# A change to a kernel

A Trainium2 kernel in raw Bass. Each change is traced through the code before it is run; then its result is given, and at the end why.

## The inputs

From the reference program:

~~~python
D_MODEL = 1024
BATCH = 1
SEQ = 512
DEPTH = 1
CHUNK = 64
Q_BLOCK = 128
N_MEM = 256
MIX_WIDTH = D_MODEL
FOX_WIDTH = MIX_WIDTH // 2
HGRN_WIDTH = MIX_WIDTH - FOX_WIDTH
FOX_HEAD_DIM = 64
FOX_HEADS = FOX_WIDTH // FOX_HEAD_DIM
HGRN_KEY_DIM = 128
HGRN_HEADS = HGRN_WIDTH // HGRN_KEY_DIM
HGRN_VAL_DIM = HGRN_WIDTH // HGRN_HEADS
X_HEADS = 4
X_HEAD_DIM = D_MODEL // X_HEADS
D_FF = 4 * D_MODEL
EPS = 1e-6
SPLITS = (FOX_WIDTH, FOX_WIDTH, FOX_WIDTH, FOX_HEADS, HGRN_WIDTH, HGRN_WIDTH, HGRN_WIDTH, HGRN_WIDTH)
IN_COLS = sum(SPLITS)
DEPTH_2 = 2
GRID_W = 64
POOL_WINDOWS = (2, 4, 8, 16)
N_POOL_GROUPS = 4
POOL_GROUP_DIM = D_MODEL // 8
POOL_DIM = N_POOL_GROUPS * POOL_GROUP_DIM
ATT_HEADS = 8
ATT_KV_HEADS = 2
ATT_HEAD_DIM = D_MODEL // 16
ATT_Q_DIM = ATT_HEADS * ATT_HEAD_DIM
ATT_KV_DIM = ATT_KV_HEADS * ATT_HEAD_DIM
ROPE_THETA = 10000.0
EVEN_IN_DIM = POOL_DIM + ATT_Q_DIM + 2 * ATT_KV_DIM
EVEN_MIX_DIM = POOL_DIM + ATT_Q_DIM
MLSTM_HEADS = 8
CONV_K = 5
def setup_inputs(seed=0):
    out = dict(first_inputs(seed))
    for name, value in second_inputs(seed + 1).items():
        if name != "x":
            out[name + "_2"] = value
    return out
def setup_inputs(seed=0):
    import zlib
    import numpy as np
    out = dict(_drawn_inputs(seed))
    spreads = {}
    factors = {'norm_mix_g': 3.332,
     'hgrn_lb_logits': 8.0,
     'hgrn_norm_g': 6.187,
     'norm_x_g': 8.0,
     'norm_mem_g': 8.0,
     'norm_ff_g': 2.985,
     'ev_b_pool_2': 6.106,
     'ev_q_gain_2': 8.0,
     'ev_k_gain_2': 8.0,
     'od_conv_b_2': 25.502}
    for name, (base, spread) in spreads.items():
        noise = np.random.default_rng([zlib.crc32(name.encode()), seed]).standard_normal(out[name].shape)
        drawn = base * np.exp(spread * noise) if base else spread * noise
        out[name] = __import__('jax').numpy.asarray(drawn.astype(out[name].dtype))
    for name, factor in factors.items():
        out[name] = (out[name] * factor).astype(out[name].dtype)
    return out
~~~

## The kernel

This version passes the check below. Parts that the changes do not touch are left out, as marked.

~~~python
from contextlib import ExitStack
import numpy as np
import concourse.bass as bass
from concourse import mybir
F32 = mybir.dt.float32
F32R = mybir.dt.float32r
BF16 = mybir.dt.bfloat16
U32 = mybir.dt.uint32
ALU = mybir.AluOpType
ACT = mybir.ActivationFunctionType
AX = mybir.AxisListType.X
P = 128
D = 1024
S = 512
KC = D // P
TB = S // P
# ... lines 17 to 21 left out
FOX_H, FOX_D = 8, 64
HG_H = 4
# ... lines 24 to 32 left out
V_MIX, V_X, V_MEM, V_FF, V_FINAL, V_LB, V_HG, V_C, V_BPOOL, V_SPOOL, V_CW, V_CB, V_QG, V_KG = (
    0, 8, 16, 24, 32, 40, 48, 49, 57, 61, 65, 105, 113, 114)
V_ROWS = 115
def plan():
    units = []
    def add(w, k0, kc, c0, cols, blocks=2):
        units.append((w, k0, kc, c0, cols, blocks))
    at = {}
    def stage(name):
        at[name] = (len(units), sum(u[5] for u in units))
    stage("in")
# ... lines 44 to 50 stand in the diff
        add("w_out", 0, KC, c0, UC)
    stage("xkv")
    for c0 in range(0, 2 * D, UC):
        add("w_xkv", 0, KC, c0, UC)
    stage("xq")
    for c0 in range(0, D, UC):
        add("w_xq", 0, KC, c0, UC)
    stage("xo")
    for c0 in range(0, D, UC):
# ... lines 60 to 62 left out
        for c0 in range(g * D, (g + 1) * D, UC):
            add("w1", 0, KC, c0, UC)
        for c0 in range(0, D, UC):
            add("w2", g * KC, KC, c0, UC)
    stage("ev_in")
    for c0 in (1024, 512, 768, 0, 256):
        add("ev_w_in_2", 0, KC, c0, UC)
    stage("ev_out")
    for c0 in range(0, D, UC):
# ... lines 72 to 92 left out
UNITS, AT = plan()
N_UNITS = len(UNITS)
BLOCK0 = [sum(u[5] for u in UNITS[:n]) for n in range(N_UNITS + 1)]
BY_ACT = [u[0].startswith("ffn_w1") for u in UNITS for _ in range(u[5])]
TAKEN = [sum(not x for x in BY_ACT[:b]) for b in range(len(BY_ACT) + 1)]
SILUS = [sum(x for x in BY_ACT[:b]) for b in range(len(BY_ACT) + 1)]
FOX_UNIT = 7
FOX_FILL = (BLOCK0[FOX_UNIT], BLOCK0[AT["out"][0]])
V_FILL = (BLOCK0[AT["od_in"][0] + 10], BLOCK0[AT["od_in"][0] + 13])
def bank(b):
    if FOX_FILL[0] <= b < FOX_FILL[1]:
        return 2 + b % 2
    return 4 + b % 2 if V_FILL[0] <= b < V_FILL[1] else b % 4
# ... lines 106 to 149 left out
def bass_block_pair(nc, a, out):
    BASE = 16512
    top = [0]
    def place(name, shape, dt, offset=None):
        size = int(np.prod(shape[1:])) * (2 if dt == BF16 else 4)
        if offset is None:
            offset = top[0]
            top[0] += -(-size // 32) * 32
        return nc.alloc_sbuf_tensor_at(name, shape, dt, offset=BASE + offset), offset
# ... lines 159 to 164 left out
    uH, UHOFF = place("uH", [P, KC, S], F32R)
    uL, ULOFF = place("uL", [P, KC, S], F32R)
# ... lines 167 to 174 left out
    T, TOFF = [], []
# ... lines 176 to 179 left out
    R, ROFF = [], []
# ... lines 181 to 184 left out
    sq, SQOFF = [], []
    for i in range(2):
        t, o = place(f"sq{i}", [P, S], F32)
        sq.append(t)
        SQOFF.append(o)
    ssum, SSOFF = place("ssum", [P, S], F32)
    gsum, GSOFF = place("gsum", [P, S], F32)
    AR = top[0]
    assert BASE + AR + 57600 <= 229344, AR
    ident = cst[:, C_IDENT, :]
    ones = cst[:, C_ONES, :]
# ... lines 196 to 214 left out
    nt1 = small[:, 172:176]
    nt2 = small[:, 176:180]
    hnt = adab[:, 0:64]
    gm = small[:, 160:168]
# ... lines 219 to 226 stand in the diff
    gi = place("gi", [P, TB, 512], F32, AR + 40960)[0]
    gg = place("gg", [P, HG_H, S], F32, AR + 49152)[0]
# ... lines 229 to 241 stand in the diff
    at_ = [place(f"at{i}", [P, TB, P], F32, HN + 12288 + 2048 * i)[0] for i in range(2)]
    qb = place("qb", [P, S], F32, HN + 16384)[0]
    kd = place("kd", [P, S], F32, HN + 18432)[0]
    eb = place("eb", [P, S], F32, HN + 20480)[0]
# ... lines 246 to 252 stand in the diff
    xk = place("xk", [P, KC, M_MEM], F32, AR + 16384)[0]
    xv = place("xv", [P, 2, D], F32, AR + 24576)[0]
    xq = place("xq", [P, KC, S], F32, AR + 32768)[0]
    mdump = place("mdump", [P, D], F32, HN)[0]
    xdump = place("xdump", [P, D], F32, AR + 20480)[0]
    mT = [place(f"mT{i}", [P, M_MEM], F32, ROFF[i])[0] for i in range(2)]
    adaw = [place(f"adaw{i}", [P, KC, UC], F32, AR + 8192 * i)[0] for i in range(ADA_RING)]
    adacc = [place(f"adacc{i}", [P, UC], F32, AR + 8192 * ADA_RING + 1024 * i)[0] for i in range(2)]
    pu = place("pu", [P, 4, S + 24], F32, AR)[0]
    evq = place("evq", [P, 5, S], F32, AR + 8704)[0]
    evv = place("evv", [P, TB, P], F32, AR + 18944)[0]
    evf = R[0]
    kdup = place("kdup", [P, 2, S], F32, AR + 20992)[0]
    cosb = place("cosb", [P, S], F32, AR + 25088)[0]
    sinb = place("sinb", [P, S], F32, AR + 27136)[0]
    icnt = place("icnt", [P, 4, S], F32, AR + 29184)[0]
    gs = place("gs", [P, 5, S], F32, UHOFF)[0]
    wpool = place("wpool", [P, 4, P], F32, AR + 37376)[0]
    pw = [place(f"pw{i}", [P, S + 24], F32, AR + 39424 + 2176 * i)[0] for i in range(2)]
    pd = place("pd", [P, 4, S], F32, AR + 43776)[0]
    cz = place("cz", [P, KC, S + 4], F32, AR)[0]
    hs = place("hs", [P, TB, D], F32, AR)[0]
    vx = place("vx", [P, TB, ML_H, ML_V + 1], F32, AR + 16512)[0]
    mo = place("mo", [P, TB, D], F32, AR + 33024)[0]
    hgain = place("hgain", [P, D], F32, AR + 49408)[0]
    wt = []
    for i in range(4):
        offset = [ULOFF + 5120 * i] * TB
# ... lines 281 to 288 left out
    irow = place("irow", [64, S], F32, TOFF[1])[0]
    lrow = place("lrow", [64, S], F32, ROFF[0])[0]
    Frow = place("Frow", [64, S], F32, ROFF[1])[0]
    Mrow = place("Mrow", [64, S], F32, SQOFF[0])[0]
    erow = place("erow", [64, S], F32, SQOFF[1])[0]
# ... lines 294 to 297 left out
    otok = place("otok", [P, TB, D], F32, AR)[0]
# ... lines 299 to 302 left out
    with ExitStack() as ctx:
        ps = [ctx.enter_context(nc.psum_tensor(f"ps{i}", [P, S], F32)) for i in range(8)]
        def sem(name):
            return ctx.enter_context(nc.semaphore(name))
        raw_in = [sem(f"raw_in{i}") for i in range(2)]
        w_hi, w_lo = sem("w_hi"), sem("w_lo")
        blk_done = sem("blk_done")
        blk_taken = sem("blk_taken")
        op_t, op_hi, op_lo = sem("op_t"), sem("op_hi"), sem("op_lo")
        sq_done, sq_added, sum_done, root_done, inv_done, bc_done = (
            sem("sq_done"), sem("sq_added"), sem("sum_done"), sem("root_done"), sem("inv_done"), sem("bc_done"))
        cst_in, x_in, vec_in, vec_tr, vec_cols = sem("cst_in"), [sem(f"x_in{i}") for i in range(TB)], sem("vec_in"), sem("vec_tr"), sem("vec_cols")
        x_tr, x_cols = sem("x_tr"), sem("x_cols")
        setup, setup_d = sem("setup"), sem("setup_d")
        dstep = sem("dstep")
        astep = sem("astep")
# ... lines 319 to 325 stand in the diff
        h_d, h_e, h_q, h_k, h_pl, h_at = sem("h_d"), sem("h_e"), sem("h_q"), sem("h_k"), sem("h_pl"), sem("h_at")
        h_eb, h_qb, h_kd, h_kt, h_kts, h_sp, h_st, h_o, h_os = (
            sem("h_eb"), sem("h_qb"), sem("h_kd"), sem("h_kt"), sem("h_kts"), sem("h_sp"), sem("h_st"), sem("h_o"), sem("h_os"))
        h_sq, h_sum, h_rs, h_t, h_inv, h_bc = sem("h_sq"), sem("h_sum"), sem("h_rs"), sem("h_t"), sem("h_inv"), sem("h_bc")
        mem_in, m_root, m_n, m_tr, m_t = sem("mem_in"), sem("m_root"), sem("m_n"), sem("m_tr"), sem("m_t")
        ada_in = [sem(f"ada_in{i}") for i in range(ADA_RING)]
        ada_step = sem("ada_step")
        ada_acc, ada_mm, mod_done = sem("ada_acc"), sem("ada_mm"), sem("mod_done")
        relu_done, silu_done = sem("relu_done"), sem("silu_done")
        e_ms, e_root, e_inv = sem("e_ms"), sem("e_root"), sem("e_inv")
        v_tr, v_row = sem("v_tr"), sem("v_row")
        ev_in, g_sq, g_sum, g_rs, g_n, g_rot, g_roped, g_dup, g_kd = (
            sem("ev_c_in"), sem("g_sq"), sem("g_sum"), sem("g_rs"), sem("g_n"), sem("g_rot"), sem("g_roped"), sem("g_dup"), sem("g_kd"))
        p_done, p_mm = sem("p_done"), sem("p_mm")
        gain_in, c_pad, c_y, c_silu, o_sig = sem("gain_in"), sem("c_pad"), sem("c_y"), sem("c_silu"), sem("o_sig")
        r_g, r_sel, r_i, r_abs, r_ln, r_rows, r_em, r_tr, r_cols = (
            sem("r_g"), sem("r_sel"), sem("r_i"), sem("r_abs"), sem("r_ln"), sem("r_rows"), sem("r_em"), sem("r_tr"), sem("r_cols"))
        mrow_out, bc_in = sem("mrow_out"), [sem(f"bc_in{i}") for i in range(BC_RING)]
        l_qk, l_w, l_a, l_wm, l_o, l_h = sem("l_qk"), sem("l_w"), sem("l_a"), sem("l_wm"), sem("l_o"), sem("l_h")
        n_sq, n_sum, n_rs, n_inv, n_h, n_tr, n_g = (
            sem("n_sq"), sem("n_sum"), sem("n_rs"), sem("n_inv"), sem("n_h"), sem("n_tr"), sem("n_g"))
        o_tr, o_cp, o_out = sem("o_tr"), sem("o_cp"), sem("o_out")
# ... lines 348 to 356 left out
        def _(sp):
# ... lines 358 to 368 left out
            rows = [("norm_mix_g", V_MIX, 8), ("norm_x_g", V_X, 8), ("norm_mem_g", V_MEM, 8), ("norm_ff_g", V_FF, 8),
# ... lines 370 to 380 left out
            for name, r0 in (("ev_q_gain_2", V_QG), ("ev_k_gain_2", V_KG)):
                for half in range(2):
                    sp.dma_start(vrow[r0:r0 + 1, half * 64:half * 64 + 64], a[name][0:1, :]).then_inc(vec_in, 16)
# ... lines 384 to 386 left out
            def gates_everywhere(h):
                if h >= 2:
                    sp.wait_ge(mx_done, TB * (h - 1))
                sp.dma_start(fbc[h % 2][:], frows[h:h + 1, :].to_broadcast([P, S])).then_inc(f_bc[h % 2], 16)
            loads(0, FOX_UNIT + 2)
            sp.wait_ge(f_rows, 1)
            sp.dma_start(frows, frow[0][:]).then_inc(f_out, 16)
# ... lines 394 to 428 left out
            sp.dma_start(icnt[:], a["icount"].rearrange("(o g) t -> o g t", o=1).to_broadcast([P, 4, S])).then_inc(ev_in, 16)
# ... lines 430 to 447 left out
            sp.dma_start(hgain[:], a["od_head_gain_2"].rearrange("o h v -> o (h v)").to_broadcast([P, D])).then_inc(gain_in, 16)
# ... lines 449 to 454 left out
            for s in range(2 * ML_H):
# ... lines 456 to 459 left out
                sp.dma_start(bcr[s % BC_RING][:], mrows[row:row + 1, :].to_broadcast([P, S])).then_inc(bc_in[s % BC_RING], 16)
# ... lines 461 to 469 left out
        def _(pool):
            def low(n, value=None):
                _, _, kc, _, c, _ = UNITS[n]
                pool.wait_ge(w_hi, (n if value is None else value) + 1)
                for k0, k1 in ((0, kc // 2), (kc // 2, kc)):
                    nc.gpsimd.tensor_tensor(wL[n % 2][:, k0:k1, 0:c], raw[n % 2][:, k0:k1, 0:c],
                                            wH[n % 2][:, k0:k1, 0:c].bitcast(F32), ALU.subtract).then_inc(w_lo, 1)
# ... lines 477 to 484 left out
            for h in range(HG_H):
                for l, L in enumerate(HG_LEVELS):
                    pool.wait_ge(h_e, v + 1)
                    z = early(dd[v % HG_RING][:], L)
                    nc.gpsimd.tensor_tensor(z, early(gk[:, h, :], L), z, ALU.mult).then_inc(h_k, 1)
                    v += 1
                    if l == 3:
# ... lines 492 to 494 left out
                        nc.gpsimd.tensor_tensor(kd[:], gk[:, h, :], ed[:], ALU.mult).then_inc(h_kd, 1)
# ... lines 496 to 509 left out
            for grp, w in enumerate(WINDOWS):
                pool.wait_ge(blk_taken, TAKEN[BLOCK0[AT["ev_in"][0]] + 7 + grp])
                src, half = pu[:, grp, :], 1
                for lev in range(grp + 1):
# ... lines 514 to 516 left out
                    dst = pw[lev % 2]
                    nc.gpsimd.tensor_tensor(dst[:, 0:n_out], src[:, 0:n_out], src[:, half:half + n_out], ALU.add).then_inc(gstep, 1)
                    g += 1
                    src, half = dst[:], 2 * half
# ... lines 521 to 525 left out
                nc.gpsimd.tensor_tensor(pd[:, grp, :], pd[:, grp, :], pu[:, grp, 8:8 + S], ALU.subtract).then_inc(p_done, 1)
# ... lines 527 to 569 left out
        def _(act):
            acts = [0]
            def chain(ins):
                acts[0] += 1
                ins.then_inc(astep, 1)
                act.wait_ge(astep, acts[0])
            def high(n, i=None, du=0, db=0):
# ... lines 577 to 580 left out
                if n >= 2:
                    act.wait_ge(blk_done, add(None if i is None else i * db, BLOCK0[n - 1]))
                nc.scalar.activation(wH[n % 2][:, 0:kc, 0:c], raw[n % 2][:, 0:kc, 0:c], ACT.Copy).then_inc(w_hi, 1)
            def squares(name, b, js, gain=None):
                for j in js:
                    act.wait_ge(blk_taken, TAKEN[b + j + 1])
                    for g in range(1 if gain is None else 2):
# ... lines 588 to 590 left out
                        scale = gain(j) if g else 1.0
                        nc.scalar.activation(sq[q % 2][:], xT[:, j, :], ACT.Square, scale=scale).then_inc(sq_done, 1)
# ... lines 593 to 599 left out
            def roots(name):
                act.wait_ge(sum_done, NORMS[name])
                act.wait_ge(inv_done, NORMS[name])
                nc.scalar.activation(root, ps[6][:, 0:4], ACT.Sqrt, bias=eps, scale=1.0 / D).then_inc(root_done, 1)
            def high_op(q, dstH, src, wait, bias=None):
                act.wait_ge(*wait)
                if bias is None:
                    nc.scalar.activation(dstH, src, ACT.Copy).then_inc(op_hi, 1)
# ... lines 608 to 613 left out
            def norm_highs(q0, shift=None, unit=None):
                for j in range(KC):
                    norm_high(q0, j, shift)
                    if j == 2 and unit is not None:
                        high(unit)
            def attention(kind):
                c = ATT[kind]
                ns = c["heads"] * TB
                width = {"cross": M_MEM, "grid": S}[kind]
                for s in range(ns + 7):
                    g = c["step0"] + s
                    if s < ns:
# ... lines 626 to 632 left out
                    if 0 <= t < ns:
# ... lines 634 to 636 left out
                        if i == 0 and h >= 2:
                            act.wait_ge(pv_done, c["pv0"] + c["pvh"] * (h - 1))
                        nc.scalar.activation(pT[h % 2][:, 0:nj, i * P:(i + 1) * P],
                                             ps[6 + (c["step0"] + t) % 2][:, 0:nj * P].rearrange("p (j t) -> p j t", j=nj),
                                             ACT.Copy).then_inc(pt_done, 1)
# ... lines 642 to 647 stand in the diff
                    if s < ns:
                        m, w = s % PR_RING, (s % TB + 1) * P
                        act.wait_ge(mx_done, s + 1)
                        nc.scalar.activation(fpr[m][:, 0:w], fpr[m][:, 0:w], ACT.Exp, bias=nmax[:, m:m + 1],
                                             accum_out=rsum[:, m:m + 1]).then_inc(ex_done, 1)
                    t = s - 3
# ... lines 654 to 662 stand in the diff
                        act.wait_ge(blk_taken, TAKEN[FOX_FILL[0] + 4])
                        nc.scalar.activation(gk[:], gk[:], ACT.Sigmoid).then_inc(h_act, 1)
                        nc.scalar.preload_act_table_set("natural_log_exp_and_others")
                    if 14 <= s < 14 + HG_H:
                        hh = s - 14
                        act.wait_ge(h_fk, hh + 1)
                        nc.scalar.activation(lnf[:, hh, :], lnf[:, hh, :], ACT.Ln).then_inc(h_ln, 1)
# ... lines 670 to 675 stand in the diff
            act.wait_ge(setup_d, 1)
            for tb in range(TB):
                act.wait_ge(x_in[tb], 16)
                chain(nc.scalar.activation(xdump[:], xtok[:, tb, :], ACT.Square, accum_out=msq[:, tb:tb + 1]))
            nc.scalar.activation(root, msq, ACT.Sqrt, bias=eps, scale=1.0 / D).then_inc(root_done, 1)
            high(0)
            norm_highs(Q0["mix_norm"])
            act.wait_ge(vec_cols, 2)
# ... lines 684 to 700 stand in the diff
                    act.wait_ge(h_d, v + 1)
                    z = dd[v % HG_RING][:]
                    nc.scalar.activation(early(z, L), early(z, L), ACT.Exp, scale=-1.0)
                    nc.scalar.activation(late(z, L), late(z, L), ACT.Exp).then_inc(h_e, 1)
                    v += 1
                    if l == 3 and h:
                        act.wait_ge(h_o, h)
                        nc.scalar.activation(ho[:, h - 1, :], ps[(h - 1) % 2][:], ACT.Copy).then_inc(h_os, 1)
                    if l == 2:
# ... lines 710 to 712 left out
                        nc.scalar.activation(eb[:], gb[:, h, :], ACT.Exp).then_inc(h_eb, 1)
# ... lines 714 to 718 left out
                nc.scalar.activation(kdT[:], ps[6][:, 0:384].rearrange("p (c d) -> p c d", c=3), ACT.Copy).then_inc(h_kts, 1)
            hr = dd[0:HG_H]
            act.wait_ge(h_o, HG_H)
            nc.scalar.activation(ho[:, HG_H - 1, :], ps[(HG_H - 1) % 2][:], ACT.Copy).then_inc(h_os, 1)
# ... lines 723 to 728 left out
            nc.scalar.activation(hstat[:, 0:16], ps[4][:, 0:16], ACT.Sqrt, bias=eps, scale=1.0 / P).then_inc(h_rs, 1)
# ... lines 730 to 737 left out
            nc.scalar.activation(mstat[:, 4:6], mstat[:, 0:2], ACT.Sqrt, bias=eps, scale=1.0 / D).then_inc(m_root, 1)
# ... lines 739 to 766 left out
            def squared_relu(i, last=False):
                for u in range(8):
                    if u < 4:
                        for c in range(2):
                            act.wait_ge(blk_done, i * 16 + (b0 + 2 * u + c + 1))
                            act.wait_ge(blk_taken, i * 16 + (t0 + 2 * u + c - 1))
# ... lines 773 to 777 left out
                    if u < 4:
                        for c in range(2):
                            act.wait_ge(blk_taken, i * 16 + (t0 + 2 * u + c + 1))
                            nc.scalar.activation(uH[:, 2 * u + c, :], T[(q0 + c) % 2][:], ACT.Copy).then_inc(op_hi, 1)
# ... lines 782 to 791 left out
            def head_norm_square(p):
                j = HEAD_ORDER[p]
                act.wait_ge(blk_taken, b + (p + 2 if p else 1))
                nc.scalar.activation(gs[:, j, :], evq[:, j, :], ACT.Square).then_inc(g_sq, 1)
            def head_norm_roots(ps_):
# ... lines 797 to 799 left out
                for p in ps_:
                    nc.scalar.activation(gs[:, HEAD_ORDER[p], :], gs[:, HEAD_ORDER[p], :], ACT.Exp, scale=-0.5).then_inc(g_rs, 1)
# ... lines 802 to 814 left out
            for j in range(2):
                act.wait_ge(g_dup, j + 1)
                nc.scalar.activation(kdup[:, j, :], ps[DUP_BANK[j]][:], ACT.Copy).then_inc(g_kd, 1)
# ... lines 818 to 821 left out
            def gated_ffn(layer):
# ... lines 823 to 826 left out
                def pair(p, i=None):
# ... lines 828 to 830 left out
                    for c in range(2):
                        act.wait_ge(blk_done, add(None if i is None else i * 24, b + c + 1))
                        act.wait_ge(blk_taken, add(taken, TAKEN[b] - 1 + c))
                        nc.scalar.activation(R[c][:], ps[(b + c) % 4][:], ACT.Silu).then_inc(silu_done, 1)
                    high(n + 2, i, 12, 24)
                    for c in range(2):
                        act.wait_ge(blk_taken, add(taken, TAKEN[b + 2 + c + 1]))
                        nc.scalar.activation(uH[:, 2 * p + c, :], T[(q0 + c) % 2][:], ACT.Copy).then_inc(op_hi, 1)
# ... lines 839 to 858 left out
            def conv_silus(js):
                for j in js:
                    act.wait_ge(c_y, j + 1)
                    nc.scalar.activation(cy[:, j, :], cy[:, j, :], ACT.Silu).then_inc(c_silu, 1)
            def output_gate(u):
                act.wait_ge(blk_taken, TAKEN[BLOCK0[n + 5 + u] + 2])
# ... lines 865 to 876 left out
            nc.scalar.activation(Frow[:], Frow[:], ACT.Ln, bias=ones[0:64, 0:1]).then_inc(r_ln, 1)
            high(n + 8)
            act.wait_ge(r_rows, 1)
            nc.scalar.activation(erow[:], erow[:], ACT.Exp, scale=-1.0).then_inc(r_em, 1)
# ... lines 881 to 897 left out
            def head_roots(h):
# ... lines 899 to 901 left out
                nc.scalar.activation(root, root, ACT.Exp, scale=-0.5).then_inc(n_rs, 1)
# ... lines 903 to 937 left out
        def _(dve):
            steps = [0]
            def chain(ins):
                steps[0] += 1
                ins.then_inc(dstep, 1)
                dve.wait_ge(dstep, steps[0])
# ... lines 944 to 978 left out
            def low_op(q, dstL, src, dstH, bias=None):
                dve.wait_ge(op_hi, q + 1)
                if bias is None:
                    nc.vector.tensor_tensor(dstL, src, dstH.bitcast(F32), ALU.subtract).then_inc(op_lo, 1)
                else:
                    nc.vector.scalar_tensor_tensor(out=dstL, in0=src, scalar=bias, in1=dstH.bitcast(F32),
                                                   op0=ALU.add, op1=ALU.subtract).then_inc(op_lo, 1)
# ... lines 986 to 1007 left out
            def take(b, out_ap, in_ap, scale=None):
                dve.wait_ge(blk_done, b + 1)
                if scale is None:
                    nc.vector.tensor_copy(out_ap, in_ap).then_inc(blk_taken, 1)
                else:
                    nc.vector.tensor_scalar(out_ap, in_ap, scale, None, ALU.mult).then_inc(blk_taken, 1)
            def residual(b, j, gate=None, value=None):
                dve.wait_ge(blk_done, (b if value is None else value) + 1)
                if gate is None:
                    nc.vector.tensor_tensor(xT[:, j, :], ps[b % 4][:], xT[:, j, :], ALU.add).then_inc(blk_taken, 1)
                else:
                    nc.vector.scalar_tensor_tensor(out=xT[:, j, :], in0=ps[b % 4][:], scalar=gate(j), in1=xT[:, j, :],
                                                   op0=ALU.mult, op1=ALU.add).then_inc(blk_taken, 1)
            def attention(kind):
                c = ATT[kind]
                ns = c["heads"] * TB
# ... lines 1024 to 1039 left out
            def fox_attention(beside):
                ns = FOX_H * TB
# ... lines 1042 to 1072 left out
            dve.sem_inc(ada_acc, ADA_RING)
            dve.sem_inc(mod_done, 1)
            l0, l1 = cols[:, V_LB:V_LB + 4], cols[:, V_LB + 4:V_LB + 8]
            chain(nc.vector.tensor_tensor(lbt[:, 8:12], l0, l1, ALU.max))
            chain(nc.vector.tensor_tensor(lbt[:, 0:4], l0, lbt[:, 8:12], ALU.subtract))
            chain(nc.vector.tensor_tensor(lbt[:, 4:8], l1, lbt[:, 8:12], ALU.subtract))
            assert steps[0] == LB_SHIFTED
            dve.wait_ge(setup, 2)
            chain(nc.vector.tensor_tensor(lbt[:, 0:4], lbt[:, 8:12], lbt[:, 12:16], ALU.add))
            chain(nc.vector.reciprocal(lbt[:, 4:8], lbt[:, 0:4]))
            chain(nc.vector.tensor_tensor(lb, lbt[:, 8:12], lbt[:, 4:8], ALU.mult))
# ... lines 1084 to 1093 stand in the diff
            def take_tokens(b, dst, c0, width=UC):
                for half in range(2):
                    take_half(b + half, dst, c0, half, width)
            dve.wait_ge(blk_done, b + 9)
            nc.vector.tensor_scalar(fz[:], ps[(b + 8) % 4][0:FOX_H, :], fbias[0:FOX_H, :], None, ALU.add).then_inc(blk_taken, 1)
            take_half(b + 9, fv, 0, 0)
            dve.wait_ge(f_l, 1)
            chain(nc.vector.tensor_scalar(frow[2][:], fz[:], 0.0, None, ALU.min))
            chain(nc.vector.tensor_tensor(frow[2][:], frow[2][:], frow[1][:], ALU.subtract))
            nc.vector.tensor_tensor_scan(frow[0][:], ones[0:FOX_H, 0:1].to_broadcast([FOX_H, S]), frow[2][:], 0.0,
                                         ALU.mult, ALU.add).then_inc(f_rows, 1)
# ... lines 1105 to 1120 stand in the diff
                    chain(nc.vector.tensor_scalar(lnf[:, h, :], gk[:, h, :], omlb[:, h:h + 1], lb[:, h:h + 1], ALU.mult, ALU.add))
                    nc.vector.tensor_scalar(gk[:, h, :], lnf[:, h, :], -1.0, 1.0, ALU.mult, ALU.add).then_inc(h_fk, 1)
# ... lines 1123 to 1131 stand in the diff
                    return
                h, l = levels[v]
                L = HG_LEVELS[l]
                if v >= HG_RING:
                    dve.wait_ge(h_pl, products(v - HG_RING))
                dve.wait_ge(h_b, h + 1)
                x = gb[:, h, :].rearrange("p (n t) -> p n t", t=2 * L)
                to = dd[v % HG_RING][:].rearrange("p (n t) -> p n t", t=2 * L)
                mid = x[:, :, L - 1:L].to_broadcast([P, S // (2 * L), 2 * L])
                nc.vector.tensor_tensor(to, x, mid, ALU.subtract).then_inc(h_d, 1)
            def level_q(v):
# ... lines 1143 to 1145 left out
                nc.vector.tensor_tensor(z, late(gq[:, h, :], HG_LEVELS[l]), z, ALU.mult).then_inc(h_q, 1)
            def level_scores(e):
# ... lines 1148 to 1153 left out
                nc.vector.copy_predicated(at_[h % 2][:],
                                          lvl[:, l, :].bitcast(U32).rearrange("p (a c) -> p a c", a=1).to_broadcast([P, TB, P]),
# ... lines 1156 to 1169 left out
            for h in range(HG_H):
                for l in range(len(HG_LEVELS)):
# ... lines 1172 to 1184 left out
                    if l == 1:
                        if h:
                            dve.wait_ge(h_kd, h)
                        x = gb[:, h, :].rearrange("p (c t) -> p c t", c=TB)
                        nc.vector.tensor_tensor(ed[:].rearrange("p (c t) -> p c t", c=TB), x[:, :, P - 1:P].to_broadcast([P, TB, P]),
                                                x, ALU.subtract).then_inc(h_t, 1)
                    if l == 3:
                        dve.wait_ge(h_eb, 2 * h + 1)
                        nc.vector.tensor_tensor(qb[:], gq[:, h, :], eb[:], ALU.mult).then_inc(h_qb, 1)
# ... lines 1194 to 1200 stand in the diff
                                                     in1=gg[:, h, :], op0=ALU.mult, op1=ALU.mult))
            dve.wait_ge(h_rs, 1)
            chain(nc.vector.tensor_scalar(hstat[:, 16:32], ps[4][:, 0:16], 1.0 / P, EPS, ALU.mult, ALU.add))
            chain(nc.vector.reciprocal(hrs[:, 0:16], hstat[:, 0:16]))
            newton(hrs[:, 0:16], hstat[:, 16:32], hrs[:, 16:32]).then_inc(h_inv, 1)
            for h in range(HG_H):
# ... lines 1207 to 1209 left out
                nc.vector.tensor_tensor(T[h % 2][:], ps[(5, 6, 7, 2)[h]][:], gg[:, h, :], ALU.mult).then_inc(op_t, 1)
# ... lines 1211 to 1239 left out
            for u in range(8):
                for c in range(2):
                    bb = b + 2 * u + c
# ... lines 1243 to 1273 left out
            def modulations(layer, i):
                n = 2 * ADA_GROUP[layer]
                dve.wait_ge(ada_mm, i * (n // 2) + (24 * layer + n // 2 + 2))
                at = bass.ds(i * n + 48 * layer, n)
                nc.vector.tensor_tensor(mod[:, at], ps[5][:, 0:n], adab[:, at], ALU.add).then_inc(mod_done, 1)
            def plus_one(layer):
                done = (4, 7)[layer]
                dve.wait_ge(mod_done, done)
                half = slice(48 * layer, 48 * layer + 48)
                nc.vector.tensor_scalar(modp[:, half], mod[:, half], 1.0, None, ALU.add).then_inc(mod_done, 1)
                dve.wait_ge(mod_done, done + 1)
            def hidden(u, i):
                for c in range(2):
# ... lines 1287 to 1289 left out
                    nc.vector.scalar_tensor_tensor(out=T[q % 2][:], in0=ps[b % 4][:], scalar=0.0, in1=R[c][:],
                                                   op0=ALU.max, op1=ALU.mult).then_inc(blk_taken, 1)
                for c in range(2):
                    q = q0 + 2 * u + c
                    dve.wait_ge(op_hi, i * 8 + (q + 1))
                    nc.vector.tensor_tensor(uL[:, 2 * u + c, :], T[q % 2][:], uH[:, 2 * u + c, :].bitcast(F32),
                                            ALU.subtract).then_inc(op_lo, 1)
# ... lines 1297 to 1379 left out
            def gated_ffn(layer):
# ... lines 1381 to 1383 left out
                def pair(p, i=None):
                    last = 0 if i is not None else 1
                    blocks, chunks = (None, None) if i is None else (i * 24, i * 8)
# ... lines 1387 to 1490 left out
            def heads_out(h, d):
# ... lines 1492 to 1499 left out
                for i in range(TB):
                    num = ps[6 + i // 2][:, (i % 2) * 129:(i % 2) * 129 + ML_V]
                    dst = hs[:, i, h * P:(h + 1) * P]
# ... lines 1503 to 1552 left out
            for o in range(2 * TB):
                tb, half = o // 2, o % 2
                dve.wait_ge(o_tr, o + 1)
                nc.vector.tensor_copy(otok[:, tb, half * 512:(half + 1) * 512], ps[4 + o % 4][:]).then_inc(o_cp, 1)
        @block.tensor
        def _(pe):
            def bank_free(b, taken=None, silus=None):
# ... lines 1560 to 1564 left out
                else:
                    pe.wait_ge(blk_taken, add(taken, TAKEN[p + 1]))
# ... lines 1567 to 1576 left out
            def feature_unit(n, xh, xl, tokens=S, need=None, i=None, du=0, dt=0, ds=0, beside=None, between=None):
# ... lines 1578 to 1580 left out
                blocks = range(UNITS[n][5])
                def chunk(c, k):
                    cs = slice(c * P, (c + 1) * P)
                    ins = parts(ps[(BLOCK0[n] + c) % 4][:, 0:tokens], (wH[n % 2][:, k, cs], wL[n % 2][:, k, cs]),
                                (xh[:, k, :], xl[:, k, :]), k == 0, k == kc - 1)
                    if k == kc - 1:
                        ins.then_inc(blk_done, 1)
# ... lines 1588 to 1607 left out
            def token_block(n, b, tbs, xh, xl, c0=0, width=UC):
                bank_free(b)
                for pos, tb in enumerate(tbs):
                    for k in range(KC):
                        ts = slice(tb * P, (tb + 1) * P)
                        ins = parts(ps[b % 4][:, pos * width:(pos + 1) * width], (xh[:, k, ts], xl[:, k, ts]),
                                    (wH[n % 2][:, k, c0:c0 + width], wL[n % 2][:, k, c0:c0 + width]), k == 0, k == KC - 1)
                ins.then_inc(blk_done, 1)
# ... lines 1616 to 1642 left out
            def attention(kind):
                c = ATT[kind]
                ns = c["heads"] * TB
                pe.wait_ge(blk_taken, TAKEN[BLOCK0[AT[{"cross": "xo", "grid": "ev_out"}[kind]][0]]])
                def scores(g, h, i):
                    hp, blk, ts = (h % 2) * 64, h // 2, slice(i * P, (i + 1) * P)
                    dst = ps[4 + g % 2]
# ... lines 1650 to 1657 left out
                def values(h):
                    hp = (h % 2) * 64
                    pe.wait_ge(pt_done, c["step0"] + TB * h + TB)
                    if kind == "cross":
                        for cc in range(2):
# ... lines 1663 to 1667 left out
                            ins.then_inc(pv_done, 1)
# ... lines 1669 to 1674 left out
                    ins.then_inc(pv_done, 1)
                if kind == "grid":
                    pe.wait_ge(g_kd, 2)
                for s in range(ns + 4):
# ... lines 1679 to 1681 left out
                    if 0 <= t < ns:
# ... lines 1683 to 1685 left out
                        if g >= 2:
                            pe.wait_ge(pt_done, g - 1)
# ... lines 1688 to 1704 left out
            pe.sem_inc(ada_mm, 2)
# ... lines 1706 to 1709 left out
            for u in range(5, FOX_UNIT):
                token_unit(n + u, hnH, hnL)
            def recurrence_units():
                for u in range(FOX_UNIT, AT["out"][0]):
                    unit_ready(u)
                    unit_whole(u)
# ... lines 1716 to 1724 stand in the diff
                                            (w[0][:, k, :], w[1][:, k, :]), k == 0, k == KC - 1)
                                end = k == KC - 1
                                last = end and pos == 1
                            else:
                                cs = slice(c * P, (c + 1) * P)
                                ins = parts(ps[bank(b)][:], (w[0][:, k, cs], w[1][:, k, cs]), (hnH[:, k, :], hnL[:, k, :]),
                                            k == 0, k == KC - 1)
                                end, last = k in (KC // 2 - 1, KC - 1), k == KC - 1
                            if last:
                                ins.then_inc(blk_done, 1)
                            if end:
                                yield
            def fox_attention():
                ns = FOX_H * TB
                beside = recurrence_units()
                pe.wait_ge(blk_taken, TAKEN[FOX_FILL[0]])
# ... lines 1741 to 1752 stand in the diff
                    if 0 <= t < ns:
                        pe.wait_ge(pn_done, t + 1)
                        if t >= 2:
                            pe.wait_ge(pt_done, t - 1)
                        for j in range(t % TB + 1):
# ... lines 1758 to 1776 stand in the diff
                pe.wait_ge(h_qb, h + 1)
                pe.wait_ge(h_st, 3 * h + 3)
                if h >= 2:
                    pe.wait_ge(h_os, h - 1)
                for c in range(TB):
                    cs = slice(c * P, (c + 1) * P)
                    hv = slice(h * P, (h + 1) * P)
                    ins = nc.tensor.matmul(ps[h % 2][:, cs], gi[:, c, hv], at_[h % 2][:, c, :], start=True, stop=(c == 0))
                    if c:
                        ins = nc.tensor.matmul(ps[h % 2][:, cs], st[:, c - 1, :], qb[:, cs], start=False, stop=True)
                ins.then_inc(h_o, 1)
            v = 0
            for h in range(HG_H):
                for l in range(8):
# ... lines 1791 to 1796 left out
                    for c in range(TB):
                        cs = slice(c * P, (c + 1) * P)
                        z = dd[v % HG_RING][:, cs]
                        k_, q_ = (z, z) if l < 7 else (gk[:, h, cs], gq[:, h, cs])
                        ins = nc.tensor.matmul(ps[2 + e % 4][:, cs], k_, q_, start=True, stop=True)
# ... lines 1802 to 1910 left out
            pe.wait_ge(blk_taken, TAKEN[BLOCK0[n] + 2])
# ... lines 1912 to 1919 left out
            pe.wait_ge(blk_taken, TAKEN[BLOCK0[AT["ev_out"][0]]])
# ... lines 1921 to 1953 left out
            for u in range(5, 10):
                token_unit(n + u, hnH, hnL)
                if u == 5:
                    pe.wait_ge(blk_taken, TAKEN[BLOCK0[n + 4] + 1])
# ... lines 1958 to 1972 left out
            def values_beside():
                for u in range(10, 13):
                    unit_ready(n + u)
                    unit_whole(n + u)
                    for c in range(2):
                        b = BLOCK0[n + u] + c
                        bank_free(b)
                        for x in range(2 * KC):
                            pos, k = x // KC, x % KC
                            ts = slice((2 * c + pos) * P, (2 * c + pos + 1) * P)
# ... lines 1983 to 1988 left out
            def out_rows(h, d):
# ... lines 1990 to 1994 left out
                for i in range(TB):
                    dst = ps[6 + i // 2][:, (i % 2) * 129:(i % 2) * 129 + 129]
                    js = range(0, i + 1) if d == 0 else range(i, TB)
                    for j in js:
                        at = (i - j if d == 0 else i) * P
# ... lines 2000 to 2003 left out
            def scores_half(h, d):
                if h >= ML_H:
                    return
                hp = (h % 2) * 64
# ... lines 2008 to 2048 left out
            for o in range(2 * TB):
                tb, half = o // 2, o % 2
# ... lines 2051 to 2055 left out
def constants():
# ... lines 2057 to 2059 left out
    half = np.arange(P) // 64
# ... lines 2061 to 2106 left out
~~~

## The check

Each version is built for the chip and then run in the instruction-level simulator with its race detector on. The run must end, and the outputs must be finite and agree with the reference within bounds. A version can fail by a data race, a semaphore race, a deadlock, NaN or inf, wrong values, a read of memory that it has not written, or a refusal by the build. The simulator fills memory that was never written with NaN and refuses most reads of bytes that still belong to an earlier tile. The race detector takes semaphore waits and drains, with what follows from them, as order. Queue order serves between TensorE's matmuls and transposes, except in the row-tile case below; on another engine it does not order a compute instruction's write after an earlier compute instruction's read, whatever the distance. It also counts as data races, when nothing orders them, two engines on one PSUM bank and 32-partition quadrant, reads included; two matmuls from different row tiles of one tiling mode into one bank and quadrant; and two Pool instructions in which different Q7 cores both read or both write the same 16 partitions, the cores being counted from each operand's start partition. A wait on an engine's compute instruction covers its earlier compute instructions. Most reads of SBUF or PSUM bytes last written under another tensor's name are refused, padding included.

## Change 1, to the kernel above

~~~diff
--- before.py
+++ after.py
@@ -44,7 +44,7 @@
     for c0 in (0, 256, 512, 768):
         add("w_in", 0, KC, c0, UC)
     add("w_in", 0, KC, 1536, P, 1)
-    for c0 in (1024, 1280, 2056, 2312, 2568, 2824, 1544, 1800, 3080, 3336):
+    for c0 in (1024, 1280, 2056, 2312, 1544, 1800, 3080, 3336, 2568, 2824):
         add("w_in", 0, KC, c0, UC)
     stage("out")
     for c0 in range(0, D, UC):
@@ -219,8 +219,6 @@
     xtok = place("xtok", [P, TB, D], F32, AR)[0]
     vrow = place("vrow", [P, P], F32, AR + 16384)[0]
     brow = place("brow", [P, P], F32, AR + 16896)[0]
-    fq = place("fq", [P, 4, S], F32, AR)[0]
-    fk = place("fk", [P, 4, S], F32, AR + 8192)[0]
     fv = place("fv", [P, TB, 512], F32, AR + 16384)[0]
     gq = place("gq", [P, HG_H, S], F32, AR + 24576)[0]
     gk = place("gk", [P, HG_H, S], F32, AR + 32768)[0]
@@ -229,13 +227,18 @@
     pr = [place(f"pr{i}", [P, S], F32, HN + (26624 if i == 3 else 2048 * i))[0] for i in range(PR_RING)]
     pT = [place(f"pT{i}", [P, TB, S], F32, HN + 6144 + 8192 * i)[0] for i in range(2)]
     fpr = R + [ssum, gsum]
-    fpT = [place(f"fpT{i}", [P, S], F32, ULOFF + 8192 + 2048 * i)[0] for i in range(4)]
+    fpT = place("fpT", [P, 20 * P], F32, ULOFF + 6144)[0]
+    qe = [place(f"qe{o}", [P, S], F32R, AR + 2048 * o)[0] for o in range(4)]
+    qd = [place(f"qd{o}", [P, S], F32R, AR + 8192 + 2048 * o)[0] for o in range(4)]
+    ke = [place(f"ke{o}", [P, S], F32R, UHOFF + 2048 * o)[0] for o in range(4)]
+    kdd = [place(f"kdd{o}", [P, S], F32R, SQOFF[0] if o == 3 else ULOFF + 2048 * o)[0] for o in range(4)]
+    kl = [place(f"kl{o}", [P, S], F32R, SQOFF[1] if o == 3 else AR + 40960 + 2048 * o)[0] for o in range(4)]
     fbc = T
     frows = nc.dram_tensor("frows", [FOX_H, S], F32, kind="Internal").ap()
     fz = place("fz", [FOX_H, S], F32, TOFF[0])[0]
-    frow = [place(f"frow{i}", [FOX_H, S], F32, o)[0] for i, o in enumerate((SQOFF[0], SQOFF[1], TOFF[1]))]
+    frow = [place(f"frow{i}", [FOX_H, S], F32, o)[0] for i, o in enumerate((ROFF[1], ROFF[0], TOFF[1]))]
     gb = place("gb", [P, HG_H, S], F32, UHOFF + 8192)[0]
-    lnf = gg
+    lnf = gb
     lvl = place("lvl", [P, 8, P], F32, AR + 8192)[0]
     ho = place("ho", [P, HG_H, S], F32, AR + 12288)[0]
     dd = R + [place(f"dd{i}", [P, S], F32, HN + 2048 * i)[0] for i in range(HG_RING - 2)]
@@ -246,7 +249,6 @@
     ed = place("ed", [P, S], F32, HN + 22528)[0]
     kdT = place("kdT", [P, 3, P], F32, HN + 24576)[0]
     st = place("st", [P, 3, P], F32, HN + 26112)[0]
-    rmask = place("rmask", [P, S], F32, SQOFF[1])[0]
     memH = place("memH", [P, KC, M_MEM], F32R, AR)[0]
     memL = place("memL", [P, KC, M_MEM], F32R, AR + 8192)[0]
     mtok = place("mtok", [P, 2, D], F32, AR + 49152)[0]
@@ -319,7 +321,7 @@
         gstep = sem("gstep")
         sc_done, mx_done, ex_done, pn_done, tp_done, pt_done, pv_done = (
             sem("sc_done"), sem("mx_done"), sem("ex_done"), sem("pn_done"), sem("tp_done"), sem("pt_done"), sem("pv_done"))
-        pv_step = sem("pv_step")
+        f_hi = sem("f_hi")
         f_l, f_rows, f_out, f_bc = sem("f_l"), sem("f_rows"), sem("f_out"), [sem(f"f_bc{i}") for i in range(2)]
         lvl_in = sem("lvl_in")
         h_act, h_fk, h_ln, h_b = sem("h_act"), sem("h_fk"), sem("h_ln"), sem("h_b")
@@ -642,6 +644,9 @@
                     for o in outputs(kind, s - 5):
                         act.wait_ge(pv_done, c["pv0"] + (o + 1 if kind == "cross" else 2 * o + 2))
                         nc.scalar.activation(uH[:, c["col0"] + o, :], ps[o % 2][:], ACT.Copy).then_inc(op_hi, 1)
+            def probs(h, i):
+                blocks = fpT.rearrange("p (b t) -> p b t", t=P)
+                return blocks[:, i:4 * i + 1:3, :] if h % 2 == 0 else blocks[:, 7 + 3 * i:8 + 4 * i, :]
             def fox_attention():
                 ns = FOX_H * TB
                 for s in range(ns + 7):
@@ -654,9 +659,10 @@
                     if 0 <= t < ns:
                         w = (t % TB + 1) * P
                         act.wait_ge(tp_done, t + 1)
-                        if t >= 4:
-                            act.wait_ge(pv_step, t - 3)
-                        nc.scalar.activation(fpT[t % 4][:, 0:w], ps[6 + t % 2][:, 0:w], ACT.Copy).then_inc(pt_done, 1)
+                        if t % TB == 0 and t >= 2 * TB:
+                            act.wait_ge(pv_done, t // TB - 1)
+                        nc.scalar.activation(probs(t // TB, t % TB), ps[6 + t % 2][:, 0:w].rearrange("p (b t) -> p b t", t=P),
+                                             ACT.Copy).then_inc(pt_done, 1)
                     if s % TB == 1 and s // TB < FOX_H:
                         high(FOX_UNIT + 1 + s // TB)
                     if s == 10:
@@ -670,6 +676,8 @@
                     if s == 27:
                         act.wait_ge(blk_taken, TAKEN[FOX_FILL[0] + 12])
                         nc.scalar.activation(gq[:], gq[:], ACT.Silu).then_inc(h_act, 1)
+                        nc.scalar.activation(gg[:], gg[:], ACT.Silu).then_inc(h_act, 1)
+                        nc.scalar.preload_act_table_set("natural_log_exp_and_others")
                     for o in outputs("fox", s - 5):
                         act.wait_ge(pv_done, 2 * o + 2)
                         nc.scalar.activation(uH[:, o, :], ps[o % 2][:], ACT.Copy).then_inc(op_hi, 1)
@@ -684,17 +692,23 @@
             nc.scalar.activation(condc, cols[:, V_C:V_C + 8], ACT.Silu).then_inc(setup, 1)
             act.wait_ge(dstep, LB_SHIFTED)
             nc.scalar.activation(lbt[:, 8:16], lbt[:, 0:8], ACT.Exp).then_inc(setup, 1)
+            def heads_high(x):
+                o, scale = x % 4, FOX_D ** -0.5 if x < 4 else 1.0
+                act.wait_ge(blk_done, x + 1)
+                nc.scalar.activation((qe, ke)[x // 4][o][0:64, :], ps[x % 4][0:64, :], ACT.Copy, scale=scale)
+                nc.scalar.activation((qd, kdd)[x // 4][o][64:128, :], ps[x % 4][64:128, :], ACT.Copy, scale=scale).then_inc(f_hi, 1)
             for u in range(FOX_UNIT):
                 high(u + 1)
+                if 1 <= u <= 4:
+                    heads_high(2 * u - 1)
+                if u < 4:
+                    heads_high(2 * u)
                 if u == 5:
                     act.wait_ge(blk_taken, TAKEN[BLOCK0[5]])
                     chain(nc.scalar.activation(frow[1][:], fz[:], ACT.Abs))
                     chain(nc.scalar.activation(frow[1][:], frow[1][:], ACT.Exp, scale=-1.0))
                     nc.scalar.activation(frow[1][:], frow[1][:], ACT.Ln, bias=ones[0:FOX_H, 0:1]).then_inc(f_l, 1)
             fox_attention()
-            act.wait_ge(blk_taken, TAKEN[FOX_FILL[1]])
-            nc.scalar.activation(gg[:], gg[:], ACT.Silu).then_inc(h_act, 1)
-            nc.scalar.preload_act_table_set("natural_log_exp_and_others")
             v = 0
             for h in range(HG_H):
                 for l, L in enumerate(HG_LEVELS):
@@ -1084,10 +1098,20 @@
             chain(nc.vector.tensor_scalar(omlb, lb, -1.0, 1.0, ALU.mult, ALU.add))
             chain(nc.vector.tensor_scalar(small[:, 148:149], cols[:, V_QG:V_QG + 1], GA_SCALE, None, ALU.mult))
             n, b = AT["in"]
-            for j in range(4):
-                take(b + j, fq[:, j, :], ps[(b + j) % 4][:], FOX_D ** -0.5)
-            for j in range(4):
-                take(b + 4 + j, fk[:, j, :], ps[(b + 4 + j) % 4][:])
+            for o in range(4):
+                dve.wait_ge(f_hi, o + 1)
+                for dst, half in ((qe[o][64:128, :], slice(0, 64)), (qd[o][0:64, :], slice(64, 128))):
+                    high = (qe, qd)[half.start // 64][o][half, :]
+                    ins = nc.vector.scalar_tensor_tensor(out=dst, in0=ps[o][half, :], scalar=FOX_D ** -0.5, in1=high.bitcast(F32),
+                                                         op0=ALU.mult, op1=ALU.subtract)
+                ins.then_inc(blk_taken, 1)
+            for o in range(4):
+                dve.wait_ge(f_hi, 4 + o + 1)
+                nc.vector.tensor_copy(ke[o][64:128, :], ps[o][0:64, :])
+                nc.vector.tensor_copy(kdd[o][0:64, :], ps[o][64:128, :])
+                nc.vector.tensor_tensor(kl[o][0:64, :], ps[o][0:64, :], ke[o][0:64, :].bitcast(F32), ALU.subtract)
+                nc.vector.tensor_tensor(kl[o][64:128, :], ps[o][64:128, :], kdd[o][64:128, :].bitcast(F32),
+                                        ALU.subtract).then_inc(blk_taken, 1)
             def take_half(b, dst, c0, half, width=UC):
                 take(b, dst[:, 2 * half:2 * half + 2, c0:c0 + width],
                      ps[bank(b)][:, 0:2 * width].rearrange("p (a c) -> p a c", a=2))
@@ -1105,16 +1129,14 @@
             take_half(b + 10, fv, 0, 1)
             take_half(b + 11, fv, UC, 0)
             take_half(b + 12, fv, UC, 1)
-            chain(nc.vector.memset(rmask[:], 1.0))
-            chain(nc.vector.memset(rmask[:].rearrange("p (c t) -> p c t", c=TB)[:, :, 0:1], 0.0))
             def recurrence_inputs(s):
                 if s % 2 == 1 and 3 <= s < 35:
                     x = (s - 3) // 2
                     bb, c = FOX_FILL[0] + x, x % 4
-                    if 4 <= x < 8:
+                    if x >= 12:
                         take_half(bb, gi, c // 2 * UC, c % 2)
                     else:
-                        take(bb, (gk, gi, gq, gg)[x // 4][:, c, :], ps[bank(bb)][:])
+                        take(bb, (gk, gq, gg)[x // 4][:, c, :], ps[bank(bb)][:])
                 if 11 <= s < 11 + HG_H:
                     h = s - 11
                     dve.wait_ge(h_act, 1)
@@ -1123,9 +1145,13 @@
                 if 18 <= s < 18 + HG_H:
                     h = s - 18
                     dve.wait_ge(h_ln, h + 1)
-                    nc.vector.tensor_tensor_scan(gb[:, h, :], rmask[:], lnf[:, h, :], 0.0, ALU.mult, ALU.add).then_inc(h_b, 1)
+                    one = ones[:, 0:1].to_broadcast([P, P])
+                    for c in range(TB):
+                        cs = slice(c * P, (c + 1) * P)
+                        ins = nc.vector.tensor_tensor_scan(gb[:, h, cs], one, lnf[:, h, cs], 0.0, ALU.mult, ALU.add)
+                    ins.then_inc(h_b, 1)
             fox_attention(recurrence_inputs)
-            dve.wait_ge(h_act, 2)
+            dve.wait_ge(h_act, 3)
             levels = [(h, l) for h in range(HG_H) for l in range(len(HG_LEVELS))]
             def level_exponent(v):
                 if v >= len(levels):
@@ -1194,7 +1220,6 @@
             level_scores(8 * HG_H - 2)
             level_scores(8 * HG_H - 1)
             states(HG_H - 1)
-            dve.wait_ge(h_act, 3)
             for h in range(HG_H):
                 dve.wait_ge(h_os, h + 1)
                 chain(nc.vector.scalar_tensor_tensor(out=gg[:, h, :], in0=ho[:, h, :], scalar=cols[:, V_HG:V_HG + 1],
@@ -1716,9 +1741,9 @@
                     for c in range(2):
                         b = BLOCK0[u] + c
                         bank_free(b)
-                        for k in range(2 * KC if u in (9, 10) else KC):
+                        for k in range(2 * KC if u >= FOX_UNIT + 6 else KC):
                             w = wH[u % 2], wL[u % 2]
-                            if u in (9, 10):
+                            if u >= FOX_UNIT + 6:
                                 pos, k = k // KC, k % KC
                                 ts = slice((2 * c + pos) * P, (2 * c + pos + 1) * P)
                                 ins = parts(ps[bank(b)][:, pos * UC:(pos + 1) * UC], (hnH[:, k, ts], hnL[:, k, ts]),
@@ -1741,12 +1766,14 @@
                 for s in range(ns + 4):
                     if s < ns:
                         h, i = s // TB, s % TB
-                        hp, blk, ts = (h % 2) * 64, h // 2, slice(i * P, (i + 1) * P)
+                        o, ts, w = h // 2, slice(i * P, (i + 1) * P), (i + 1) * P
+                        own = slice((h % 2) * 64, (h % 2) * 64 + 64)
+                        q, k = (qe, qd)[h % 2][o], (ke, kdd)[h % 2][o]
                         dst = ps[4 + s % 2]
                         if s >= 2:
                             pe.wait_ge(mx_done, s - 1)
-                        nc.tensor.matmul(dst[:, 0:(i + 1) * P], fq[hp:hp + 64, blk, ts], fk[hp:hp + 64, blk, 0:(i + 1) * P],
-                                         start=True, stop=False)
+                        nc.tensor.matmul(dst[:, 0:w], q[:, ts], k[:, 0:w], start=True, stop=False)
+                        nc.tensor.matmul(dst[:, 0:w], q[own, ts], kl[o][own, 0:w], start=False, stop=False)
                         nc.tensor.matmul(dst[:, ts], identb[:], causalb[:], start=False, stop=True).then_inc(sc_done, 1)
                     next(beside, None)
                     t = s - 3
@@ -1758,19 +1785,17 @@
                             ins = nc.tensor.transpose(ps[6 + t % 2][:, j * P:(j + 1) * P], fpr[t % PR_RING][:, j * P:(j + 1) * P], ident)
                         ins.then_inc(tp_done, 1)
                     t = s - 4
-                    if 0 <= t < ns:
-                        h, i = t // TB, t % TB
+                    if 0 <= t < ns and t % TB == TB - 1:
+                        h = t // TB
                         hp = (h % 2) * 64
                         pe.wait_ge(pt_done, t + 1)
-                        if i == 0 and h % 2 == 0 and h >= 4:
+                        if h % 2 == 0 and h >= 4:
                             pe.wait_ge(op_lo, Q0["mix"] + h // 2 - 1)
-                        for j in range(i + 1):
-                            ins = nc.tensor.matmul(ps[h // 2 % 2][hp:hp + 64, i * P:(i + 1) * P], fv[:, j, h * 64:(h + 1) * 64],
-                                                   fpT[t % 4][:, j * P:(j + 1) * P], start=(j == 0), stop=(j == i))
-                        ins.then_inc(pv_step, 1)
-                        if i == TB - 1:
-                            pe.wait_ge(pv_step, t + 1)
-                            pe.sem_inc(pv_done, 1)
+                        blocks = fpT.rearrange("p (b t) -> p b t", t=P)
+                        for j in range(TB):
+                            ins = nc.tensor.matmul(ps[h // 2 % 2][hp:hp + 64, j * P:S], fv[:, j, h * 64:(h + 1) * 64],
+                                                   blocks[:, 4 * j:3 * j + 4, :] if h % 2 == 0 else blocks[:, 7 + 4 * j:17 + j:3, :], start=(j == 0), stop=(j == TB - 1))
+                        ins.then_inc(pv_done, 1)
             fox_attention()
             def head_out(h):
                 pe.wait_ge(h_at, 8 * h + 8)
~~~

### Trace

**Step 1. The diff, hunk by hunk.**
- plan: the `w_in` units at 2568 and 2824 move to the end of the stage.
- Placement: `fq`, `fk` and `rmask` go. `qe`, `qd`, `ke`, `kdd`, `kl` come as F32R. `fpT` becomes one 20-block tensor, `frow` moves to ROFF/TOFF, and `lnf = gb`.
- Semaphores: `pv_step` goes, `f_hi` comes.
- ACT: `probs`, a new `fpT` wait, an earlier Silu of `gg`, and `heads_high`. The trailing wait and Silu go.
- DVE: blocks 0..7 are split into high and low parts, `recurrence_inputs` is re-indexed, the scan runs per chunk, and `h_act` 3 is awaited earlier.
- PE: token blocks for units 13 and 14, scores of two F32R products plus the mask, and values once per head.

**Step 2. Does the new unit order agree with its consumers?**
Units 0..3 are blocks 0..7, unit 4 is block 8, units 5 and 6 are blocks 9..12. So `FOX_FILL` is (13, 29) and `AT["out"]` is unit 15. Units 7,8 are 2056/2312 (`gk`), 9,10 are 1544/1800 (`gq`), 11,12 are 3080/3336 (`gg`), 13,14 are 2568/2824 (`gi`). `(gk, gq, gg)[x // 4]` and `x >= 12` match, and `u >= FOX_UNIT + 6` is u >= 13. For x = 12..15, `take_half(bb, gi, c // 2 * UC, c % 2)` fills every quarter of `gi`. A token block yields twice, like a feature block, so the pacing stays: block x is finished at PE step 2x+1 and taken at DVE step 2x+3.

**Step 3. Do heads 0..7 flow without a cycle?**
ACT order: u=0 gives `high(1)`, x=0; u=1 gives `high(2)`, x=1,2; u=2 x=3,4; u=3 x=5,6; u=4 x=7. `f_hi` therefore rises in x order. `high(2)` needs blk_done 2 and x=2 needs 3, which uses `high(1)`. x=4 needs block 4 in bank 0, hence blk_taken 1, which DVE gives after f_hi 1. `high(4)` needs blk_done 6, hence block 1 taken, after f_hi 2. `high(5)` needs 8, hence block 3 taken, after f_hi 4. Nothing closes a cycle. ACT and DVE share bank o, but `dve.wait_ge(f_hi, o + 1)` puts DVE after both ACT reads, and PE's reuse follows blk_taken.

**Step 4. Are the split operands right and legal?**
Even head: `qe[o]` rows 0:64 hold the high q and rows 64:128 hold `ps[o][0:64]*0.125 - high`. `ke` holds the rounded k in both halves. The 128-row product is qh·kh + ql·kh, and `q[own]` with `kl[o][own]` adds qh·kl. For the odd head, `half.start // 64` is 1, so `qd` rows 64:128 are high and 0:64 low; `kdd` mirrors that. Only ql·kl is lost.
Each DVE instruction has at most one PSUM input, and its two inputs start in the same partition. Outputs go to 64 partitions at start 0 or 64. The scale 0.125 is exact, and ACTIVATE applies it before the function.

**Step 5. Are the new bytes free, and written first under their own names?**
`qe`/`qd` cover AR..16384, where `xtok` was. ACT writes after `blk_done` 1, which follows PE's transposes; ACT's own `xtok` reads are chained.
`kl[0..2]` sit at AR+40960..47104, under `gi`. They serve heads 0..5, steps 0..23. DVE first writes `gi` at s=27 after blk_done of x=12, which PE increments at step 25, so the reads are covered.
`ke[o]` is `uH[:, o]`: ACT writes it after `pv_done` 2o+2, behind the scores of both heads in the PE queue. `kdd[0..2]` under `uL[:, o]` follow that through op_hi. `kdd[3]` and `kl[3]` take the sq slots, and `frow` has left those.
`uL[:, 3]` overlaps `fpT` blocks 0..3; it is written after pv_done 8, when head 7 is read. Who used these bytes earlier in setup is in left-out lines.

**Step 6. Does `frow` in R collide with `fpr`?**
`frow[0]` is R[1], read by the DMA to `frows`; DVE writes `fpr[1]` at s=1. The gate rows return through `fbc`, loaded from `frows`. DVE's wait on `f_bc` is in left-out lines, but the scores need that row at s=0. `frow[1]` is read by a chained DVE operation before s=0.

**Step 7. The `fpT` block map.**
Even heads: `i:4*i+1:3` gives 0; 1,4; 2,5,8; 3,6,9,12. Reads `4*j:3*j+4` give 0..3; 4..6; 8,9; 12. Block (j,i) is i+3j on both sides.
Odd heads: 7; 10,11; 13..15; 16..19. Reads `7+4*j:17+j:3` give 7,10,13,16; 11,14,17; 15,18; 19. Those are 7+3i+j on both sides.
The two sets are disjoint. The last byte is 6144+10240 = 16384, the end of `uL`.
`fpT.rearrange` is called on what `place` returns rather than on `fpT[:]`. The printed lines do not show a refusal, so this remains a build doubt.

**Step 8. Overwrite and PSUM in the value product.**
At t=8 ACT waits `pv_done` 1, so head 0 has been read; at t=28 it waits 6, so head 5 has. At t=4 the odd set is fresh.
PE runs head 0 at s=7 after pt_done 4, which ACT gives at its s=6. ACT's t=8 comes at s=11, so no cycle appears. Head 7 runs at PE s=35, the last trip of range(36).
The j=0 matmul starts over all 512 columns; j=1..3 add on columns 128j:512. The Trainium skill's PSUM page says `first_mm` clears only the `has_written` bits of the bank in the written quadrants, not the data; odd heads use partitions 64..127, so the even half survives. `op_lo` still guards bank reuse from h=4. `then_inc(pv_done, 1)` gives 8 in all.

**Step 9. Row tiles in the score bank.**
The three matmuls use 128, 64 and 128 rows. Row tiles 0 and 64 of the 64-row mode meet a bank only across heads: s=2 and s=4 both use bank 4. `pe.wait_ge(mx_done, s - 1)` at s=4 waits for 3, after DVE has consumed s=2, so they are ordered.

**Step 10. `lnf = gb`, the scan and `gg`.**
DVE writes `lnf` (chained) and then reads it for `gk`; h_fk covers that before ACT's in-place Ln. The scan waits h_ln, runs in place element by element, and restarts at 0.0 for each chunk, as the mask did. `h_b` on the last scan covers the earlier ones. `gg` is written from s=19 and no longer carries `lnf`.
At s=27 ACT waits for x=11, taken at DVE s=25, whose block ended at PE s=23. `h_act` reaches 3 there, so DVE's later wait is met.
The removed ACT wait on `TAKEN[FOX_FILL[1]]` leaves ACT's next work behind `h_d`, which DVE issues after all its takes. PE's `gi` reads follow DVE's `h_qb`.

**Step 11. Weighing.**
No fault was followed to the end. The riskiest new access is `gi` over `kl[0..2]`, closed by blk_done of x=12 in `take_half`. What is left is unseen early users of UL/UH/R and the handle-level `rearrange`. A pass is expected.

Verdict before the run: it passes the check (chance of passing: 80 in 100).

### Result

The version passed the check. It also gave the right result on a Trainium2 chip.

## Why change 1 passed

A near version failed with a data race:

~~~text
RaceCondition: Single-core race (core 0)
WRITE(fpT_90) without proper synchronization with prior op READ(fpT_90) which is PE instruction #579, but this WRITE is only synchronized with PE instructions through #577.
Prior Instruction I-8236 :  PE Matmult out=[dt.float32@ps0_set+128:[[512, 64], [1, 384]]] in=[dt.float32@fpT_90_set+512:[[2560, 128], [384, 3], [1, 128]], dt.float32@fv_79_set+512:[[2048, 128], [1, 64]]] start_tensor_calc=False stop_tensor_calc=False tile_size=(128, 64) tile_position=(0, 0) 
[cut]
~~~

From that version to this one:

~~~diff
--- before.py
+++ after.py
@@ -646,6 +646,6 @@
                         nc.scalar.activation(uH[:, c["col0"] + o, :], ps[o % 2][:], ACT.Copy).then_inc(op_hi, 1)
             def probs(h, i):
-                at = h % 2 * 7 + 3 * i
-                return fpT[:, at * P:(at + i + 1) * P]
+                blocks = fpT.rearrange("p (b t) -> p b t", t=P)
+                return blocks[:, i:4 * i + 1:3, :] if h % 2 == 0 else blocks[:, 7 + 3 * i:8 + 4 * i, :]
             def fox_attention():
                 ns = FOX_H * TB
@@ -662,5 +662,6 @@
                         if t % TB == 0 and t >= 2 * TB:
                             act.wait_ge(pv_done, t // TB - 1)
-                        nc.scalar.activation(probs(t // TB, t % TB), ps[6 + t % 2][:, 0:w], ACT.Copy).then_inc(pt_done, 1)
+                        nc.scalar.activation(probs(t // TB, t % TB), ps[6 + t % 2][:, 0:w].rearrange("p (b t) -> p b t", t=P),
+                                             ACT.Copy).then_inc(pt_done, 1)
                     if s % TB == 1 and s // TB < FOX_H:
                         high(FOX_UNIT + 1 + s // TB)
@@ -1791,8 +1792,8 @@
                         if h % 2 == 0 and h >= 4:
                             pe.wait_ge(op_lo, Q0["mix"] + h // 2 - 1)
-                        rows = fpT[:, h % 2 * 7 * P:(h % 2 * 7 + 13) * P].rearrange("p (b t) -> p b t", t=P)
+                        blocks = fpT.rearrange("p (b t) -> p b t", t=P)
                         for j in range(TB):
                             ins = nc.tensor.matmul(ps[h // 2 % 2][hp:hp + 64, j * P:S], fv[:, j, h * 64:(h + 1) * 64],
-                                                   rows[:, 4 * j:10 + j:3, :], start=(j == 0), stop=(j == TB - 1))
+                                                   blocks[:, 4 * j:3 * j + 4, :] if h % 2 == 0 else blocks[:, 7 + 4 * j:17 + j:3, :], start=(j == 0), stop=(j == TB - 1))
                         ins.then_inc(pv_done, 1)
             fox_attention()
~~~

The easiest place to break was `fpT`. ACT writes an odd head's first tile while PE may still be reading the even head before it, because `act.wait_ge(pv_done, t // TB - 1)` only covers the head two back, and for a head's first tile nothing else makes ACT wait for the head just before. From the second tile on, the `tp_done` wait is on transposes that PE issues after that head's value matmuls, so it covers them. A head's first block must therefore lie outside the blocks of the head before it, which disjoint sets ensure. `probs` now gives even heads {0,1,2,3,4,5,6,8,9,12} and odd heads {7,10,11,13..19}, and PE's slices read the same sets.

The near version placed tile i contiguously from `h % 2 * 7 + 3 * i`: even {0,3,4,6..12}, odd {7,10,11,13..19}, sharing 7, 10 and 11, of which only 7 belongs to a first tile. The message names a PE read at `fpT_90_set+512` with step 384 and count 3: blocks 4, 7, 10. With `fv_79_set+512` and `ps0_set+128`, that is head 0, j=1. The printed part does not name the writer; by the waits it is ACT's t=4, head 1's block 7, the only write to those blocks that no wait puts after this read. Its `tp_done` wait covers the single transpose that PE issues just before head 0's value matmuls. That fits "through #577" with j=1 as #579.

The deciding rule comes from the code and the message: one engine's write needs a wait that covers another engine's earlier read of the same bytes, and a wait on a transpose does not cover a later matmul.

The trace in hindsight. The forecast was right. Step 7 decided it: it listed both block sets, matched writes to reads and found them disjoint. Step 8 recounted the `pv_done` waits, which alone leave adjacent heads unordered.



Step 5 left the earlier users of the setup bytes to unprinted lines and took PE's `xtok` transposes from them; step 6 did so for DVE's `f_bc` wait, and step 9 for the score consumer's wait. The result settles the doubt over `fpT.rearrange` being accepted by the build, and shows no refused or racing access to the reused UL, UH and R bytes.

To carry over. When two alternating consumers share one packed buffer and the wait only covers the one two back, list the exact blocks that each parity writes and reads and check that the two sets are disjoint; matching strides between writer and reader are not enough.
